# A change to a kernel

A Trainium2 kernel in raw Bass. Each change is traced through the code before it is run; then its result is given, and at the end why.

## The inputs

From the reference program:

~~~python
D_MODEL = 1024
BATCH = 1
SEQ = 256
DEPTH = 2
D_MIX = D_MODEL
SSD_INNER = D_MIX // 2
SSD_HEAD_DIM = 64
SSD_HEADS = SSD_INNER // SSD_HEAD_DIM
SSD_GROUPS = 2
SSD_STATE = 128
SSD_CONV = 4
SSD_CHUNK = 128
SSD_XBC = SSD_INNER + 2 * SSD_GROUPS * SSD_STATE
POOL_WIDTH = D_MIX // 4
POOL_GROUPS = 4
POOL_GROUP_DIM = POOL_WIDTH // POOL_GROUPS
ATTN_WIDTH = D_MIX - SSD_INNER - POOL_WIDTH
ATTN_HEAD_DIM = 64
ATTN_HEADS = ATTN_WIDTH // ATTN_HEAD_DIM
ROPE_DIM = ATTN_HEAD_DIM // 4
ROPE_THETA = 500000.0
MOBA_BLOCK = 256
MOBA_TOPK = 3
MOBA_QCHUNK = 64
D_FF = 2816
RMS_EPS = 1e-6
OFF_Z = 0
OFF_XBC = OFF_Z + SSD_INNER
OFF_DT = OFF_XBC + SSD_XBC
OFF_POOL = OFF_DT + SSD_HEADS
OFF_Q = OFF_POOL + POOL_WIDTH
OFF_K = OFF_Q + ATTN_WIDTH
OFF_V = OFF_K + ATTN_WIDTH
IN_COLS = OFF_V + ATTN_WIDTH
GRID_W = 64
CTX_LEN = 256
HEAD_DIM = 64
N_HEADS_A = 8
N_KV_A = 2
N_HEADS_B = 8
N_KV_B = 2
G_A = N_HEADS_A // N_KV_A
G_B = N_HEADS_B // N_KV_B
QA = N_HEADS_A * HEAD_DIM
def setup_inputs(seed=0):
    out = dict(first_inputs(seed))
    for name, value in second_inputs(seed + 1).items():
        if name != "x":
            out[name + "_2"] = value
    return out
def setup_inputs(seed=0):
    import zlib
    import numpy as np
    out = dict(_drawn_inputs(seed))
    spreads = {}
    factors = {'conv_b': 4.274,
     'ctx_2': 6.201,
     'ada_b_2': 4.182,
     'norm1_g_2': 3.318,
     'norm2_g_2': 3.616,
     'qnorm_a_2': 8.0,
     'knorm_a_2': 8.0,
     'qnorm_b_2': 8.0,
     'knorm_b_2': 8.0,
     'sink_b_2': 8.0}
    for name, (base, spread) in spreads.items():
        noise = np.random.default_rng([zlib.crc32(name.encode()), seed]).standard_normal(out[name].shape)
        drawn = base * np.exp(spread * noise) if base else spread * noise
        out[name] = jnp.asarray(drawn.astype(out[name].dtype))
    for name, factor in factors.items():
        out[name] = (out[name] * factor).astype(out[name].dtype)
    return out
~~~

## The kernel

This version passes the check below. Parts that the changes do not touch are left out, as marked.

~~~python
from contextlib import ExitStack, contextmanager
import numpy as np
import concourse.bass as bass
from concourse import mybir
F32 = mybir.dt.float32
F32R = mybir.dt.float32r
ACT = mybir.ActivationFunctionType
ALU = mybir.AluOpType
AX = mybir.AxisListType.X
P = 128
S = 256
NT = S // P
D = 1024
KD = D // P
DEPTH = 2
# ... lines 16 to 18 left out
FC = 256
FB = FC // P
N1 = F1 // FC
NX = FE // FC
NM = NE * NX
GC = 512
PIECE = 2048
# ... lines 26 to 28 left out
OFF_XBC, OFF_DT, OFF_U, OFF_Q, OFF_K, OFF_V = 512, 1536, 1544, 1800, 2056, 2312
# ... lines 30 to 42 left out
PER_TURN = {'act_ff1': {'a_done': 2,
             'a_free': 2,
# ... lines 45 to 50 left out
 'act_ff2': {'a_done': 2,
             'a_free': 2,
# ... lines 53 to 58 left out
 'act_ffn': {'a_done': 2,
             'a_free': 2,
# ... lines 61 to 66 left out
 'dve_ff1': {'ada_bias0': 16,
# ... lines 68 to 72 left out
             'hi': 6,
# ... lines 74 to 76 left out
 'dve_ff2': {'ada_bias0': 16,
# ... lines 78 to 82 left out
             'hi': 6,
# ... lines 84 to 86 left out
 'dve_ffn': {'hi': 6, 'ht_hi': 2, 'sg0': 2, 'sg1': 2},
# ... lines 88 to 110 left out
        before = dict(self.count)
# ... lines 112 to 147 left out
def build(nc, T, out, mods, kept):
    ctx = ExitStack()
    with ctx:
# ... lines 151 to 158 left out
        sem = Sems()
        raw = sb("raw", [P, 3, PIECE])
        a_hi, a_lo = sb("a_hi", [P, 2, 2, PIECE], F32R), sb("a_lo", [P, 2, 2, PIECE], F32R)
# ... lines 162 to 169 left out
        sg = sb("sg", [P, NT, FC])
        hb = sb("hb", [P, NT, FC])
# ... lines 172 to 232 left out
        crow = [raw[0:1, 2, c * GC:(c + 1) * GC] for c in range(2)]
# ... lines 234 to 289 left out
        before, count_to = rpart(0, P), rpart(P, P)
# ... lines 291 to 295 left out
        above, of_rank, times_id = rpart(432, NE, NE), rpart(496, NE, NE), rpart(560, NE, NE)
        by_expert, by_rank = rpart(624, 4, NE), rpart(656, 4, NE)
        sorted_by = rpart(688, 4, NE, NE)
        slot_gate = rpart(944, 8)
        twice = rpart(952, NT, 2, P // 2)
        onehot = [arena[:, ARENA - i * SLOTS - SLOTS:ARENA - i * SLOTS] for i in range(2)]
        assert e_at // 4 + 2 * SLOTS <= ARENA
        yc_hi, yc_lo = xg_hi[:, :, 0:P], xg_lo[:, :, 0:P]
        a2_hi, a2_lo, b2 = x_lo[:, :, 0:P], x_lo[:, :, P:2 * P], x_hi[:, :, 0:P]
        y2_hi, y2_lo = (x[:].rearrange("p k s -> p (k s)").rearrange("p (i n) -> p i n", n=D) for x in (x_hi, x_lo))
        onehot2 = [h[:].rearrange("p b s -> p (b s)")[:, 0:S] for h in (ht_hi, ht_lo)]
        BH = P // 2
        down_hi, down_lo = (d_hi, e_hi), (d_lo, e_lo)
        raws = [raw[:, 0, :], raw[:, 1, :], raw[:, 2, :], xn[:].rearrange("p t n -> p (t n)")]
        def tall(r):
            i = r - TALL
            return CAPS[i], slice(OFFS[i], OFFS[i] + CAPS[i])
        def summed(r):
            return P if r == LAST else CAPS[r - TALL]
        def banks_of(c):
            return 4 + c % 2, 5 - c % 2
        CONV_UNITS = [1024, 2048, 0, 1536, 2560, 512]
        def pair_of(p):
            return p // 8, p // 4 % 2, p % 4
        PAIRS = 16
        def heads_of(p):
            y, t, g = pair_of(p)
            return slice(t * 16 + y * 8 + 2 * g, t * 16 + y * 8 + 2 * g + 2)
        def values_of(u):
            return u // 4, u // 2 % 2, u % 2, (4 if u >= 14 else 6) + u % 2
        def out_of(n, half=None):
            y, t = n // 2, n % 2
            g0, ng = (0, 4) if half is None else (2 * half, 2)
            return slice(4 * y + g0, 4 * y + g0 + ng), slice(t * P, (t + 1) * P), slice(g0 * P, (g0 + ng) * P)
        XT = ((6, 7, 0, 1), (2, 3, 6, 7))
        def turned_x(t, k):
            return psum[:, XT[t][k // 2], (k % 2) * P:(k % 2) * P + P]
        block = ctx.enter_context(nc.Block())
        def colsof(row):
            return row.rearrange("(k p) -> p k", p=P)
        def kview(w):
            return w.rearrange("(k p) n -> p k n", p=P)
        IN_UNITS = [(OFF_DT, 8), (1024, 512), (512, 512), (OFF_U, 512), (OFF_K, 512), (0, 512)]
        @block.sync
        def _(sp):
            seen = Seen()
            def piece(j, src, dst, free=None):
                free = free or f"split{j}"
                sp.wait_ge(sem[free], seen(free))
                sp.sem_inc(sem["past_wait"], 1)
                sp.dma_start(dst, src).then_inc(sem[f"raw{j}"], 16)
            def plain(w, c0, n):
                v = kview(w)
                for j in range(2):
                    dst = raw[:, j, 0:4 * n].rearrange("p (k n) -> p k n", n=n)
                    piece(j, v[:, 4 * j:4 * j + 4, bass.ds(c0, n)], dst)
            def gate_up(wg, wu, c0, free=None):
                for j, w in enumerate((wg, wu)):
                    piece(j, kview(w)[:, :, bass.ds(c0, FC)],
                          raw[:, j, :].rearrange("p (k n) -> p k n", n=FC), free and f"{free}{j}")
            def down(wd, c0):
                piece(2, wd[bass.ds(c0, FC), :].rearrange("(b p) n -> p b n", p=P),
                      raw[:, 2, :].rearrange("p (b n) -> p b n", n=D))
            def ffn(label, wg, wu, wd, after, ada=None, loaded=False, halved=False, free=None):
                if halved:
                    for j in range(2):
                        sp.wait_ge(sem[f"split{j}"], seen(f"split{j}"))
                        for i, w in enumerate((wg, wu)):
                            sp.dma_start(raw[:, j, i * D:(i + 1) * D].rearrange("p (k n) -> p k n", n=FC),
# ... lines 365 to 370 stand in the diff
                            seen(f"split{j}")
                    gate_up(wg, wu, FC)
                if ada is None:
                    with seen.loop(sp, label, N1 - 2) as i:
                        gate_up(wg, wu, i * FC + 2 * FC)
# ... lines 376 to 381 stand in the diff
                    sp.sem_inc(sem["past_wait"], 1)
                    with seen.loop(sp, label, 4) as i:
                        for q in range(2):
                            sp.wait_ge(sem[f"ada_acc{q}"], seen(f"ada_acc{q}"))
# ... lines 386 to 394 stand in the diff
                down(wd, (N1 - 2) * FC)
                seen("split2")
                after[1]()
            def layer(l):
                W = {k: T[k][l] for k in ("ff1_w_gate", "ff1_w_up", "ff1_w_down", "w_in", "w_out",
                                          "ff2_w_gate", "ff2_w_up", "ff2_w_down")}
                ffn("sp_ff1", W["ff1_w_gate"], W["ff1_w_up"], W["ff1_w_down"],
                    [lambda: plain(W["w_in"], *IN_UNITS[0]), lambda: plain(W["w_in"], *IN_UNITS[1])],
                    ada=(T["ada_w_2"][l], 0, 1), loaded=l > 0, halved=l == 0)
                for u in IN_UNITS[2:]:
                    plain(W["w_in"], *u)
                plain(W["w_out"], 0, GC)
                for c in range(2):
                    for j in range(2):
                        piece(j, kview(T["ada_w_2"][0])[:, 4 * j:4 * j + 4, bass.ds(l * D + c * GC, GC)],
                              raw[:, j, :].rearrange("p (k n) -> p k n", n=GC), f"ctx_used{j}" if c else None)
                seen("xt_psum", 4 * NT if l == 0 else 8 * NT + 7)
                sp.wait_ge(sem["xt_psum"], seen("xt_psum"))
                sp.sem_inc(sem["past_wait"], 1)
                for j in range(2):
                    sp.dma_start(wo_raw[:, j, :].rearrange("p (k n) -> p k n", n=GC),
                                 kview(W["w_out"])[:, 4 * j:4 * j + 4, GC:2 * GC]).then_inc(sem["last_in"], 16)
                if l + 1 < DEPTH:
                    first = [lambda: gate_up(T["ff1_w_gate"][l + 1], T["ff1_w_up"][l + 1], 0),
                             lambda: gate_up(T["ff1_w_gate"][l + 1], T["ff1_w_up"][l + 1], FC)]
                else:
                    first = [lambda: plain(T["attn_w_in_2"][0], 0, GC), lambda: plain(T["attn_w_in_2"][0], GC, GC)]
                ffn("sp_ff2", W["ff2_w_gate"], W["ff2_w_up"], W["ff2_w_down"], first, ada=(T["ada_w_2"][l], 1, 2), free="ctx_used")
            sp.dma_start(res[:], T["x"][0].rearrange("(t p) n -> p t n", p=P)).then_inc(sem["x_in"], 16)
            for l in range(DEPTH):
                layer(l)
            wi = T["attn_w_in_2"][0]
            plain(wi, 2 * GC, GC)
            plain(wi, 512, 256)
            plain(wi, 1280, 256)
            for c in range(2):
                plain(T["attn_w_out_2"][0], c * GC, GC)
            ffn("sp_ffn", T["ffn_w_gate_2"][0], T["ffn_w_up_2"][0], T["ffn_w_down_2"][0],
                [lambda: plain(T["conv_w_in_2"][0], CONV_UNITS[0], GC),
                 lambda: plain(T["conv_w_in_2"][0], CONV_UNITS[1], GC)])
            for c0 in CONV_UNITS[2:]:
                plain(T["conv_w_in_2"][0], c0, GC)
            for c in range(2):
                plain(T["conv_w_out_2"][0], c * GC, GC)
            plain(T["router_w_2"][0], 0, NE)
            mg, mu = T["moe_w_gate_2"][0], T["moe_w_up_2"][0]
            md = T["moe_w_down_2"][0]
            sp.wait_ge(sem["m_rows"], 1)
            for i, x in enumerate((x_hi, x_lo)):
                sp.dma_start(kept[i], f(x[:])).then_inc(sem["x_kept"], 16)
            sp.wait_ge(sem["m_ids"], 1)
            expert = {}
            for n, (what, c) in enumerate(PIECES):
                r, j = ORDER[c]
                if r not in expert:
                    expert[r] = sp.value_load(ids_int[0:1, r:r + 1], min_val=0, max_val=NE - 1)
                if n == FIRST:
                    sp.wait_ge(sem["m_xg"], KD + KD // 2)
                if BEFORE[n] is not None:
                    sp.wait_ge(sem["m_split"], BEFORE[n] + 1)
                to, arrived = raws[HOME[n]], sem[f"m_raw{HOME[n]}"]
                if n < 2:
                    for i, w in enumerate((mg, mu)):
                        sp.dma_start(to[:, i * D:(i + 1) * D].rearrange("p (k n) -> p k n", n=FC),
                                     kview(w[expert[r]])[:, 4 * n:4 * n + 4, 0:FC]).then_inc(arrived, 16)
                    continue
                if what < 2:
                    w = kview((mg, mu)[what][expert[r]])[:, :, j * FC:(j + 1) * FC]
                    sp.dma_start(to.rearrange("p (k n) -> p k n", n=FC), w).then_inc(arrived, 16)
                else:
                    w = md[expert[r]][j * FC:(j + 1) * FC, :].rearrange("(b p) n -> p b n", p=P)
                    sp.dma_start(to.rearrange("p (b n) -> p b n", n=D), w).then_inc(arrived, 16)
            for t in range(NT):
                for h in range(2):
                    cols = slice(h * 512, h * 512 + 512)
                    sp.wait_ge(sem["final"], 2 * t + h + 1)
                    sp.dma_start(out[0, t * P:(t + 1) * P, cols], res[:, t, cols]).then_inc(sem["stored"], 16)
            sp.wait_ge(sem["stored"], 64)
        @block.gpsimd
        def _(pool):
# ... lines 475 to 527 left out
            def pool_branch(l):
                W = T["pool_w"][l]
                pool.wait_ge(sem["uq_out"], seen("uq_out"))
                pool.sem_inc(sem["past_wait"], 1)
                n = PAD + S
                a, b = uw
                src, dst = a, b
                link(nc.gpsimd.tensor_copy(um[:], a[:, :, PAD:n]))
                for g in range(4):
                    w = 1 << g
                    lo = 2 * w - 1
                    link(nc.gpsimd.tensor_tensor(dst[:, :, lo:n], src[:, :, lo:n], src[:, :, lo - w:n - w], ALU.add))
                    rows = slice(64 * (g % 2), 64 * (g % 2) + 64)
                    c = g // 2
                    link(nc.gpsimd.tensor_tensor(pm[rows, c, :], dst[rows, c, PAD:n],
                                                 rcnt[rows, c, :], ALU.mult))
                    src, dst = dst, src
                nc.gpsimd.tensor_tensor(um[:], pm[:], um[:], ALU.subtract).then_inc(sem["pooled"], 1)
            def mixer_loads(l):
                for dst, src in [(convw, T["conv_w"][l].rearrange("j (c p) -> p j c", p=P)),
                                 (convb, T["conv_b"][l].rearrange("(c p) -> p c", p=P)),
                                 (dskip, bc(T["d_skip"][l])), (dtb, T["dt_bias"][l].unsqueeze(1)),
                                 (alog, T["a_log"][l].unsqueeze(1))] + [
                                 (poolw[64 * (g % 2):64 * (g % 2) + 64, g // 2, 64 * (g % 2):64 * (g % 2) + 64],
                                  T["pool_w"][l, g]) for g in range(4)]:
                    pool.dma_start(dst, src, allow_slow_non_contiguous=True).then_inc(sem["mix_par"], 16)
            for l in range(DEPTH):
                if l == 0:
                    gains_in()
                else:
                    columns([(0, colsof(T["ff1_norm_pre"][l]))])
                row(T["ff1_norm_post"][l])
                mixer_loads(l)
                modulation(l, "pool_ada1", 0)
                columns([(0, colsof(T["mix_norm_pre"][l]))])
                row(T["mix_norm_post"][l])
                for c in range(2):
                    pool.dma_start(crow[c], T["ada_b_2"][0][bass.ds(l * D + c * GC, GC)].unsqueeze(0)).then_inc(sem["ctx_bias"], 16)
                pool_branch(l)
                gains_in()
                pool.dma_start(gcol[:, 0, 0:4], colsof(T["ssd_norm"][l]), allow_slow_non_contiguous=True).then_inc(sem["gain"], 16)
                pool.dma_start(gcol[:, 0, 4:6], colsof(T["pool_scale"][l]), allow_slow_non_contiguous=True).then_inc(sem["gain"], 16)
                nc.gpsimd.memset(gcol[:, 0, 6:8], 1.0).then_inc(sem["gain_one"], 1)
                for c in range(2):
                    if c:
                        columns([(0, colsof(T["ff2_norm_pre"][l]))])
                    pool.wait_ge(sem["ctx_row"], seen("ctx_row", 2))
                    pool.sem_inc(sem["past_wait"], 1)
                    pool.dma_start(M[0, 0, bass.ds(l * D + c * GC, GC)].unsqueeze(0), crow[c]).then_inc(sem["ctx_stored"], 16)
                row(T["ff2_norm_post"][l])
                modulation(l, "pool_ada2", 1)
                pool.wait_ge(sem["ctx_stored"], seen("ctx_stored", 32))
            def part(l, r, i):
                return M[l, r, i * D:(i + 1) * D]
            G1, G2 = T["norm1_g_2"], T["norm2_g_2"]
            columns([(0, colsof(G1[0])), (1, colsof(part(0, 1, 0))), (2, colsof(part(0, 1, 1)))])
            row(part(0, 1, 2))
            load(ctxr, T["ctx_2"][0].rearrange("(t p) n -> p t n", p=P), "ctx_in")
            for dst, src in [(before, T["c_before"]), (count_to, T["c_count"]), (band[:], T["c_band"]),
                             (rope2, T["c_rope2"]), (nsink, bc(T["sink_b_2"][0])),
                             (convw2, T["conv_w_2"][0].rearrange("j (c p) -> p j c", p=P))] + [
                             (qkg[:, i, :], bc(T[n][0])) for i, n in enumerate(
                                 ("qnorm_a_2", "qnorm_b_2", "knorm_a_2", "knorm_b_2"))]:
                load(dst, src, "att_in")
            columns([(0, colsof(G1[0])), (1, colsof(part(0, 0, 0))), (2, colsof(part(0, 0, 1)))])
            pool.wait_ge(sem["att_in"], 16 * 10)
            for y in range(2):
                pool.wait_ge(sem["q_out"], y + 1)
                for t in range(NT):
# ... lines 597 to 602 stand in the diff
                row(part(l, 1, i + 2))
                if (l, i) == (1, 0):
                    seen("x_lo", KD)
            pool.wait_ge(sem["x_kept"], 32)
            pool.wait_ge(sem["m_spread_done"], 1)
            for i, x in enumerate((x_hi, x_lo)):
                pool.dma_start(f(x[:]), kept[i]).then_inc(sem["x_back"], 16)
            pool.wait_ge(sem["x_back"], 32)
        @block.tensor
        def _(pe):
            seen = Seen()
            seen.count.update({"raw0": 16, "raw1": 16, "split0": 1, "split1": 1, "split2": 1, "x_lo": 8, "ada_acc0": 1, "ada_acc1": 1})
            pe.sem_inc(sem["a_done"], 2)
            pe.sem_inc(sem["d_done"], 1)
            par = [0]
            def mm3(o, xh, xl, wh, wl, start, last):
                pe.matmul(o, xh, wh, start=start, stop=False, skip_group_check=True)
                pe.matmul(o, xh, wl, start=False, stop=False, skip_group_check=True)
                return pe.matmul(o, xl, wh, start=False, stop=last, skip_group_check=True)
            def keep_busy(bank, n):
                for _ in range(n):
                    pe.matmul(bank[:, 0:P], ident[:], ident[:], start=True, stop=True)
            def split_in():
                for j in range(2):
                    pe.wait_ge(sem[f"split{j}"], seen(f"split{j}"))
            def wview(n):
                b = par[0]
                return [w[:, b, :, 0:4 * n].rearrange("p j (k n) -> p j k n", n=n) for w in (a_hi, a_lo)]
            fresh = [0]
            def x_in(k):
                if fresh[0] and (fresh[0] == 1 or k % 2 == 0):
                    pe.wait_ge(sem["x_lo"], seen("x_lo", fresh[0]))
                if k == KD - 1:
                    fresh[0] = 0
            def turn_rows(t):
                for k in range(KD):
                    if k % (KD // 2) == 0:
                        pe.wait_ge(sem["res_ready"], seen("res_ready"))
                    ins = pe.transpose(turned_x(t, k), res[:, t, k * P:(k + 1) * P], ident[:])
                    if k % 2:
                        ins.then_inc(sem["xt_psum"], 1)
            def gate_up_by_tiles():
                split_in()
                b = par[0]
                for t in range(NT):
                    arrived = ("x_lo0", "x_lo")[t]
                    for k in range(KD):
                        pe.wait_ge(sem[arrived], seen(arrived))
                        wh, wl = (w[:, b, :, k * FC:(k + 1) * FC] for w in (a_hi, a_lo))
                        ins = mm3(psum[:, 4 + t, :].rearrange("p (a n) -> p a n", n=FC),
                                  x_hi[:, k, t * P:(t + 1) * P], x_lo[:, k, t * P:(t + 1) * P],
                                  wh, wl, k == 0, k == KD - 1)
                        if t == 0 and k == 5:
                            turn_rows(1)
                    ins.then_inc(sem["a_done"] if t else sem["gu0"], 1)
                par[0] ^= 1
            HELD = [[v.rearrange("p (k n) -> p k n", n=GC) for v in w] for w in ([h[:] for h in wo_hi], [wo_lo[:, j, :] for j in range(2)])]
            def plain_tok(outs, n, c0=0, w=None, last=True, rows=False, between=None, held=None):
                w = w or n
                wh, wl = held or [[v[:, j] for j in range(2)] for v in wview(n)]
                for t in range(NT):
                    for k in range(KD):
                        x_in(k)
                        if between and t and k == 5:
                            between(0)
                        ins = mm3(outs[t], x_hi[:, k, t * P:(t + 1) * P], x_lo[:, k, t * P:(t + 1) * P],
                                  wh[k // 4][:, k % 4, c0:c0 + w], wl[k // 4][:, k % 4, c0:c0 + w],
                                  k == 0, k == KD - 1)
                    if rows and t == 0:
                        ins.then_inc(sem["y0"], 1)
                if last:
                    ins.then_inc(sem["a_done"], 1)
                    par[0] ^= 0 if held else 1
            def plain_tr(outs, n, last=True):
# ... lines 677 to 685 left out
                if last:
                    ins.then_inc(sem["a_done"], 1)
# ... lines 688 to 690 left out
            def gate_up():
                split_in()
                b = par[0]
                for t in range(NT):
                    for k in range(KD):
                        x_in(k)
                        wh, wl = (w[:, b, :, k * FC:(k + 1) * FC] for w in (a_hi, a_lo))
                        ins = mm3(psum[:, 4 + t, :].rearrange("p (a n) -> p a n", n=FC),
                                  x_hi[:, k, t * P:(t + 1) * P], x_lo[:, k, t * P:(t + 1) * P],
                                  wh, wl, k == 0, k == KD - 1)
                    ins.then_inc(sem["a_done"] if t else sem["gu0"], 1)
# ... lines 702 to 712 left out
            def down(first):
                pe.wait_ge(sem["split2"], seen("split2"))
                pe.wait_ge(sem["ht"], seen("ht"))
                for t in range(NT):
                    ins = down_tile(t, d_hi, d_lo, ht_hi, ht_lo, first, False)
                ins.then_inc(sem["d_done"], 1)
# ... lines 719 to 739 left out
            def first_gate_up():
                for half in range(2):
                    pe.wait_ge(sem[f"split{half}"], seen(f"split{half}"))
                    for t in range(NT):
                        for k in range(4 * half, 4 * half + 4):
                            if t == 0:
                                x_in(k)
                            wh, wl = (w[:, 0, :, k * FC:(k + 1) * FC] for w in (a_hi, a_lo))
                            ins = mm3(psum[:, 4 + t, :].rearrange("p (a n) -> p a n", n=FC),
                                      x_hi[:, k, t * P:(t + 1) * P], x_lo[:, k, t * P:(t + 1) * P],
                                      wh, wl, k == 0, k == KD - 1)
                        if half:
                            ins.then_inc(sem["a_done"] if t else sem["gu0"], 1)
# ... lines 753 to 765 left out
            def ffn(label, n, ada=False, halved=False, by_tiles=False, next_by_tiles=False):
# ... lines 767 to 773 left out
                gate_up(); down(True)
# ... lines 775 to 777 left out
                with seen.loop(pe, label, (n - 3) // 2 - ada):
                    for q in range(2):
                        gate_up(); down(False)
# ... lines 781 to 783 left out
                if ada:
                    gate_up(); down(False); column_sum(1); turn_hidden()
                    gate_up(); down(False); turn_hidden()
                for _ in range((n - 3) % 2):
                    gate_up(); down(False); turn_hidden()
# ... lines 789 to 840 left out
            def moe_gate_up(c):
# ... lines 842 to 849 left out
                for t in range(2 if r < TALL else 1):
                    if t and c:
                        pe.wait_ge(sem["m_ht"], c)
                    for k in range(KD):
# ... lines 854 to 857 left out
                        wh, wl = (w[:, c % 2, :, k * FC:(k + 1) * FC] for w in (a_hi, a_lo))
                        o = psum[0:rows, banks_of(c)[t], :].rearrange("p (a n) -> p a n", n=FC)
# ... lines 860 to 971 left out
            def mixer():
# ... lines 973 to 986 left out
                def z_tile(t):
# ... lines 988 to 991 left out
                    if t:
                        ins.then_inc(sem["a_done"], 1)
                        par[0] ^= 1
                def context(c, bank):
                    if c == 0:
                        for j in range(2):
                            seen(f"raw{j}", 16 * (N1 + len(IN_UNITS) + 1))
                    for j in range(2):
                        pe.wait_ge(sem[f"raw{j}"], seen(f"raw{j}", 16))
                        for k in range(4):
                            ins = pe.matmul(bank[32 * k:32 * k + 32, :], cs[:, 4 * j + k, 0:1].broadcast_to([P, 32]),
                                            raw[:, j, k * GC:(k + 1) * GC], start=j == 0, stop=j == 1)
                        ins.then_inc(sem[f"ctx_used{j}"], 1)
                    if c:
                        for j in range(2):
                            seen(f"raw{j}", 16 * N1)
# ... lines 1008 to 1097 left out
            for l in range(DEPTH):
# ... lines 1099 to 1101 left out
                ffn("pe_ff1", N1, True, l == 0, l > 0)
                seen("res_ready", 2 * NT)
                to_x(16); mixer()
                ffn("pe_ff2", N1, True, by_tiles=True, next_by_tiles=l + 1 < DEPTH)
# ... lines 1106 to 1154 left out
            event("q_split2"); event("q_split2"); event("q_split2")
# ... lines 1156 to 1175 left out
            to_x(20); ffn("pe_ffn", N1)
# ... lines 1177 to 1192 left out
        def _(act):
            seen = Seen()
            seen.count.update({"a_done": 2, "y_done": 1, "raw0": 16, "raw1": 16})
# ... lines 1196 to 1203 left out
            def unit():
                act.wait_ge(sem["a_done"], seen("a_done"))
            def unit_skip():
                seen("a_done")
            def split_piece(j, n=PIECE, early=0):
                if j == 0:
                    act.wait_ge(sem["a_done"], seen("a_free") - early)
                act.wait_ge(sem[f"raw{j}"], seen(f"raw{j}", 16))
                go(a_hi[:, par[0], j, 0:n], raw[:, j, 0:n], ACT.Copy).then_inc(sem["hi"], 1)
                par[0] ^= j
            def split_a(n=PIECE):
                split_piece(0, n)
                split_piece(1, n)
            def split_half(j):
                if j == 0:
                    seen("a_free")
                act.wait_ge(sem[f"raw{j}"], seen(f"raw{j}", 16))
                go(a_hi[:, 0, :, j * D:(j + 1) * D], raw[:, j, :].rearrange("p (i n) -> p i n", n=D), ACT.Copy).then_inc(sem["hi"], 1)
                par[0] ^= j
            def split_d():
                act.wait_ge(sem["d_done"], seen("d_free"))
                act.wait_ge(sem["raw2"], seen("raw2", 16))
                go(d_hi[:], raw[:, 2, :], ACT.Copy).then_inc(sem["hi"], 1)
# ... lines 1227 to 1229 left out
            def silu(t, scaled):
                go(sg[:, t, :], psum[:, 4 + t, 0:FC], ACT.Silu, scale=xscale[:, t:t + 1] if scaled else 1.0).then_inc(sem[f"sg{t}"], 1)
            def period(u, ahead, last=False, scaled=False):
# ... lines 1233 to 1240 left out
                if last:
                    seen("d_free")
                    act.wait_ge(sem["last_in"], seen("last_in", 16))
                    go(w2_hi[:], xn[:].rearrange("p t n -> p (t n)"), ACT.Copy).then_inc(sem["hi"], 1)
                unit()
                silu(1, scaled)
            def ffn(label, n, nxt, split=False, scaled=False, by_tiles=False):
# ... lines 1248 to 1255 left out
                for t in range(NT):
# ... lines 1257 to 1259 left out
                    if t == 0 and not by_tiles:
                        split_piece(0)
# ... lines 1262 to 1281 left out
            def passage(wait, mean_of=None, piece=False):
                for t in range(NT):
# ... lines 1284 to 1288 left out
                    if t == 0:
                        if piece:
                            split_piece(1)
# ... lines 1292 to 1334 left out
            def passage_by_tiles(mean_of, wait, of_mixer):
# ... lines 1336 to 1345 left out
                split_piece(0, early=1 if of_mixer else 0)
# ... lines 1347 to 1355 left out
                split_piece(1)
# ... lines 1357 to 1365 left out
            def mixer():
# ... lines 1367 to 1396 left out
                for j in range(2):
                    seen(f"raw{j}", 32)
# ... lines 1399 to 1431 left out
                seen("a_free")
                act.wait_ge(sem["last_in"], seen("last_in", 32))
                for j in range(2):
                    go(wo_hi[j][:], wo_raw[:, j, :], ACT.Copy).then_inc(sem["hi"], 1)
            act.wait_ge(sem["pool_zero"], 8)
            table(ACT.Sqrt)
            for l in range(DEPTH):
# ... lines 1439 to 1446 left out
                ffn("act_ff1", N1, 4 * 8, l > 0, l > 0)
                passage(ffn_done(N1), D / 4, True)
                to_x(False); mixer()
                split_piece(0, early=1)
                split_piece(1)
                passage_by_tiles(D, unit, True)
                ffn("act_ff2", N1, PIECE, True, True, l + 1 < DEPTH)
                if l + 1 < DEPTH:
                    passage_by_tiles(D / 4, lambda: act.wait_ge(sem["d_done"], seen("y_done", N1)), False)
            passage(ffn_done(N1), D / 4, True)
            q5 = qq.rearrange("p t (y g v d) -> p t y v g d", y=2, v=2, d=64)
            def heads(ap):
                return ap.rearrange("p (g d) -> p g d", d=64)
            to_x()
            act.wait_ge(sem["ctx_in"], 16)
            pre_norm(lambda t: ctxr[:, t, :], lambda t: None)
            unit()
            for t in range(NT):
                for v in range(2):
                    ins = go(q5[:, t, 0, v], heads(psum[:, 4 + t, v * 256:(v + 1) * 256]), ACT.Copy)
            ins.then_inc(sem["heads_out"], 1)
            act.wait_ge(sem["heads_out"], 1)
            qsq3 = qsq.rearrange("p (t n) -> p t n", t=NT)
            go(qsq3[:, :, 0:512], qq[:, :, 0:512], ACT.Square).then_inc(sem["q_out"], 1)
            split_a()
            unit()
            go(kk[:, 2:4, 0:P], psum[:, 6:8, 0:P], ACT.Copy)
            go(vk[:, 2:4, 0:P], psum[:, 6:8, P:2 * P], ACT.Copy)
            for t in range(NT):
                ins = go(q5[:, t, 1, 0], heads(psum[:, 6 + t, 256:512]), ACT.Copy)
            ins.then_inc(sem["heads_out"], 1)
            split_a(4 * 256)
            unit()
            to_x()
            split_a(4 * 256)
            for t in range(NT):
                go(q5[:, t, 1, 1], heads(psum[:, 4 + t, 0:256]), ACT.Copy)
            go(vk[:, 2:4, P:2 * P], psum[:, 4:6, 384:512], ACT.Copy)
            link(go(kk[:, 2:4, P:2 * P], psum[:, 4:6, 256:384], ACT.Copy))
            go(qsq3[:, :, 512:1024], qq[:, :, 512:1024], ACT.Square).then_inc(sem["q_out"], 1)
            go(ksq[:, 512:1024], kk[:, 2:4, :].rearrange("p t n -> p (t n)"), ACT.Square).then_inc(sem["squares"], 1)
            event("sum_ready")
            go(rms, rms, ACT.Sqrt, scale=1.0 / 64, bias=epsc[:, 0:1]).then_inc(sem["head_root"], 1)
            for y, b in ((0, 6), (1, 0)):
                unit()
                ins = go(kk[:, 0:2, y * P:(y + 1) * P], psum[:, b:b + 2, 0:P], ACT.Copy)
                go(vk[:, 0:2, y * P:(y + 1) * P], psum[:, b:b + 2, P:2 * P], ACT.Copy).then_inc(sem["heads_out"], 1)
            link(ins)
            go(ksq[:, 0:512], kk[:, 0:2, :].rearrange("p t n -> p (t n)"), ACT.Square).then_inc(sem["squares"], 1)
            event("sum_ready")
            go(ctx_rms, ctx_rms, ACT.Sqrt, scale=1.0 / 64, bias=epsc[:, 0:1]).then_inc(sem["head_root"], 1)
            table(ACT.Exp)
            event("qk2_psum")
            blocks = psum[:, 0:4, :].rearrange("p b (h s) -> p (b h) s", s=S)
            go(x_hi[:, 0:4, :], blocks[:, 0:4], ACT.Copy).then_inc(sem["qk_hi2"], 1)
            go(x_hi[:, 4:8, :], blocks[:, 4:8], ACT.Copy).then_inc(sem["qk_hi2"], 1)
            event("qk2_psum")
            go(k_hi, psum[:, 4:6, :], ACT.Copy).then_inc(sem["qk_hi2"], 1)
            def exps(p):
                act.wait_ge(sem["amax"], 4 * DEPTH + p + 1)
                h = heads_of(p)
                for v in range(2):
                    n = 2 * p + v
                    go(prob2[p % 2][:, v, :], psum[:, 2 * (p % 2) + v, :], ACT.Exp, scale=rms[:, h][:, v:v + 1], bias=sm2[:, 1, n:n + 1],
                       accum_out=sm2[:, 2, n:n + 1]).then_inc(sem["probs2"], 1)
                if pair_of(p)[0]:
                    go(sm2[:, 0, 2 * p:2 * p + 2], sm2[:, 0, 2 * p:2 * p + 2], ACT.Exp).then_inc(sem["sink_exp"], 1)
            def turned_probs(p):
                y, t, g = pair_of(p)
                n = p // 4
                for v in range(2):
                    act.wait_ge(sem["pT2_psum"], 2 * p + v + 1)
                    if n > 1 and g == 0:
                        act.wait_ge(sem["pv2_psum"], 2 * (n - 2) + 2)
                    go(pT2[n % 2][v][:, :, g * P:(g + 1) * P], psum[:, 4 + v, :].rearrange("p (j q) -> p j q", q=P), ACT.Copy
                       ).then_inc(sem["pT2"], 1)
            def values_out(n, half=None):
                k, q, at = out_of(n, half)
                act.wait_ge(sem["pv2_psum"], 2 * n + (1 if half == 0 else 2))
                go(out_t[64:P, k, q], psum[64:P, 5 if half else 7, at].rearrange("p (g q) -> p g q", q=P), ACT.Copy).then_inc(sem["out_v1"], 1)
            def out_hi(k, done):
# ... lines 1528 to 1539 stand in the diff
                if p in (11, 13):
                    out_hi(p - 11, 2)
            table(ACT.Sqrt)
            for half in range(2):
                values_out(3, half)
                out_hi(4 + 2 * half, 4 + half)
            unit()
            split_a()
            unit()
            passage(None); to_x(); table(ACT.Silu); ffn("act_ffn", N1, PIECE)
            passage(None, None, True); to_x()
            for half in range(2):
                if half:
                    split_a()
                unit()
                go(cg, psum[:, 4 + 2 * half:6 + 2 * half, :].rearrange("p b (h s) -> p (b h) s", s=S), ACT.Copy).then_inc(sem["cg"], 1)
                split_a(); unit()
                split_a(); unit()
                if half == 0:
                    event("cg_used")
            event("mixed_conv")
            for k in range(KD):
                go(x_hi[:, k, :], mod[:, k, :], ACT.Copy).then_inc(sem["x_hi"], 1)
            split_a()
            unit()
            split_a(4 * NE)
            unit()
            passage(None); to_x()
            unit()
            event("top2")
            go(lg[:, 6, :, 0:1], lg[:, 6, :, 0:1], ACT.Exp).then_inc(sem["top2_exp"], 1)
            table(ACT.Silu)
            def hi(n):
                what, c = PIECES[n]
                act.wait_ge(sem[f"m_raw{HOME[n]}"], RAW_AT[n])
                if what < 2:
                    if c > 1:
                        act.wait_ge(sem["m_half"], HALVES[c - 1])
                    to = a_hi[:, c % 2, what, :]
                else:
                    if c > 1:
                        act.wait_ge(sem["m_down"], c - 1)
                    if c == 1:
                        act.wait_ge(sem["m_xg_lo"], KD + KD // 2)
                    to = down_hi[c % 2][:]
                of = raws[HOME[n]]
                if n < 2:
                    to, of = a_hi[:, 0, :, n * D:(n + 1) * D], of.rearrange("p (i n) -> p i n", n=D)
                go(to, of, ACT.Copy).then_inc(sem["m_hi"], 1)
            def gathered2(pair):
                act.wait_ge(sem["m_xg"], pair + 1)
                for k in (2 * pair, 2 * pair + 1):
                    of = psum[:, k // 2, (k % 2) * S:(k % 2) * S + P + BH]
                    go(a2_hi[:, k, :], of[:, 0:P], ACT.Identity, bias=gcol[:, 1, k:k + 1], scale=gcol[:, 3, k:k + 1])
                    ins = go(b2[:, k, 0:BH], of[:, P:P + BH], ACT.Identity, bias=gcol[:, 1, k:k + 1], scale=gcol[:, 3, k:k + 1])
                ins.then_inc(sem["m_xg_hi"], 1)
            def gathered(k):
                act.wait_ge(sem["m_xg"], KD // 2 + k + 1)
                bank = k % 3
                go(xg_hi[:, k, :], psum[:, bank, 0:PLAIN], ACT.Identity, bias=gcol[:, 1, k:k + 1],
                   scale=gcol[:, 3, k:k + 1])
                go(x_both[:, k, 0:P // 2], psum[:, bank, PLAIN:SLOTS], ACT.Identity, bias=gcol[:, 1, k:k + 1],
                   scale=gcol[:, 3, k:k + 1]).then_inc(sem["m_xg_hi"], 1)
            act.wait_ge(sem["x_kept"], 32)
            gathered2(0)
            gathered2(1)
            hi(0)
            gathered2(2)
            hi(1)
# ... lines 1609 to 1621 left out
            def moe_silu(c, t):
# ... lines 1623 to 1632 left out
                go(sg[0:rows, t, :], psum[0:rows, banks_of(c)[t], 0:FC], ACT.Silu).then_inc(sem["m_sg"], 1)
# ... lines 1634 to 1656 left out
            for c in range(NM):
# ... lines 1658 to 1662 left out
                if c + 1 < NM:
                    hi(n)
                if two:
                    moe_silu(c, 0)
                if c + 1 < NM:
                    hi(n + 1)
# ... lines 1669 to 1672 left out
                hi(n)
# ... lines 1674 to 1676 left out
        def _(dve):
            seen = Seen()
            seen.count.update({"a_done": 2, "y_done": 1})
# ... lines 1680 to 1695 left out
            def unit():
                dve.wait_ge(sem["a_done"], seen("a_done"))
            def unit_skip(n=1):
                seen("a_done", n)
            def split_piece(j, n=PIECE):
                event("hi")
                V.tensor_tensor(a_lo[:, par[0], j, 0:n], raw[:, j, 0:n], f(a_hi[:, par[0], j, 0:n]),
                                ALU.subtract).then_inc(sem[f"split{j}"], 1)
                par[0] ^= j
            def split_a(n=PIECE):
                split_piece(0, n)
                split_piece(1, n)
            def split_half(j):
                event("hi")
                h, o = (w[:, 0, :, j * D:(j + 1) * D] for w in (a_hi, a_lo))
                V.tensor_tensor(o, raw[:, j, :].rearrange("p (i n) -> p i n", n=D), f(h), ALU.subtract).then_inc(sem[f"split{j}"], 1)
                par[0] ^= j
            def split_d():
                event("hi")
                V.tensor_tensor(d_lo[:], raw[:, 2, :], f(d_hi[:]), ALU.subtract).then_inc(sem["split2"], 1)
# ... lines 1716 to 1719 left out
            def hidden(t, scale):
                event(f"sg{t}")
                up = psum[:, 4 + t, FC:2 * FC]
# ... lines 1723 to 1726 left out
            def period(u, ahead, scale=None, ada=None, last=False):
# ... lines 1728 to 1734 left out
                if last:
                    event("hi")
# ... lines 1737 to 1753 left out
            def ffn(label, n, nxt, scale=None, ada=False, split=False, by_tiles=False):
# ... lines 1755 to 1762 left out
                for t in range(NT):
# ... lines 1764 to 1767 left out
                    if t == 0 and not by_tiles:
                        split_piece(0)
# ... lines 1770 to 1816 left out
            def passage(wait, eps=None, piece=False, n_gain=1):
                event("gain_row", 16)
                column_scale(n_gain)
                for t in range(NT):
# ... lines 1821 to 1840 left out
                    if t == 0 and piece:
                        split_piece(1)
# ... lines 1843 to 1863 left out
            def passage_by_tiles(eps, wait, of_mixer):
# ... lines 1865 to 1879 left out
                split_piece(0)
# ... lines 1881 to 1893 left out
                split_piece(1)
# ... lines 1895 to 1898 left out
            def mixer():
# ... lines 1900 to 2018 left out
                for j in range(2):
                    event("hi")
# ... lines 2021 to 2027 left out
            for l in range(DEPTH):
# ... lines 2029 to 2036 left out
                ffn("dve_ff1", N1, 4 * 8, by_row if l else None, ada=True, split=l > 0)
                passage(ffn_done(N1), 4 * EPS, True)
# ... lines 2039 to 2041 left out
                ffn("dve_ff2", N1, PIECE, by_row, ada=True, split=True, by_tiles=l + 1 < DEPTH)
                if l + 1 < DEPTH:
                    passage_by_tiles(4 * EPS, lambda: dve.wait_ge(sem["d_done"], seen("y_done", N1)), False)
            passage(ffn_done(N1), 4 * EPS, True, 3)
# ... lines 2046 to 2103 left out
            for y in range(2):
                event("qk_hi2")
                V.tensor_tensor(x_lo[:, 4 * y:4 * y + 4, :], blocks[:, 4 * y:4 * y + 4], f(x_hi[:, 4 * y:4 * y + 4, :]),
                                ALU.subtract).then_inc(sem["q_split2"], 1)
            event("qk_hi2")
            V.tensor_tensor(k_lo, psum[:, 4:6, :], f(k_hi), ALU.subtract).then_inc(sem["q_split2"], 1)
            def maxima(p):
                y, t, g = pair_of(p)
                c = slice(2 * p, 2 * p + 2)
                dve.wait_ge(sem["scores"], 4 * DEPTH + p + 1)
# ... lines 2114 to 2140 left out
            for p in range(PAIRS):
# ... lines 2142 to 2144 left out
                if p in (2, 4, 7, 9):
                    split_piece(int(p in (4, 9)))
# ... lines 2147 to 2156 left out
            to_x(3); ffn("dve_ffn", N1, PIECE)
            passage(ffn_done(N1), None, True, 3)
# ... lines 2159 to 2230 left out
            def piece_lo(n):
                what, c = PIECES[n]
                dve.wait_ge(sem["m_hi"], n + 1)
                h, o = (a_hi[:, c % 2, what, :], a_lo[:, c % 2, what, :]) if what < 2 else (down_hi[c % 2][:], down_lo[c % 2][:])
                of = raws[HOME[n]]
                if n < 2:
                    h, o = (w[:, 0, :, n * D:(n + 1) * D] for w in (a_hi, a_lo))
# ... lines 2238 to 2300 left out
            def moe_hidden(c, t):
# ... lines 2302 to 2318 left out
                V.scalar_tensor_tensor(hb[0:rows, t, :], sg[0:rows, t, :], g, psum[0:rows, banks_of(c)[t], FC:2 * FC],
# ... lines 2320 to 2404 left out
def kernel(**inputs):
# ... lines 2406 to 2418 left out
    mods = nc.dram_tensor("mods", (DEPTH, 2, ADA), F32).ap()
# ... lines 2420 to 2423 left out
~~~

## The check

Each version is built for the chip and then run in the instruction-level simulator with its race detector on. The run must end, and the outputs must be finite and agree with the reference within bounds. A version can fail by a data race, a semaphore race, a deadlock, NaN or inf, wrong values, a read of memory that it has not written, or a refusal by the build. The simulator fills memory that was never written with NaN and refuses most reads of bytes that still belong to an earlier tile.

## Change 1, to the kernel above

~~~diff
--- before.py
+++ after.py
@@ -365,6 +365,8 @@
                                          kview(w)[:, 4 * j:4 * j + 4, 0:FC]).then_inc(sem[f"raw{j}"], 16)
                     gate_up(wg, wu, FC)
                 elif not loaded:
+                    if free:
+                        sp.wait_ge(sem["last_in"], seen("last_in", 32))
                     gate_up(wg, wu, 0, free)
                     if free:
                         for j in range(2):
@@ -376,6 +378,7 @@
                         down(wd, i * FC)
                 else:
                     gate_up(wg, wu, 2 * FC)
+                    down(wd, 0)
                     if ada[1]:
                         sp.wait_ge(sem["ctx_stored"], seen("ctx_stored", 32))
                     sp.wait_ge(sem["res_ready"], seen("res_ready", ada[2] * 2 * NT))
@@ -386,9 +389,8 @@
                             sp.sem_inc(sem["past_wait"], 1)
                             sp.dma_start(adaw[:, q], kview(ada[0])[:, :, bass.ds(i * 2 * AC + (ada[1] * 8 + q) * AC, AC)]
                                          ).then_inc(sem[f"ada_in{q}"], 16)
-                            down(wd, i * 2 * FC + q * FC)
                             gate_up(wg, wu, i * 2 * FC + (3 + q) * FC)
-                    down(wd, (N1 - 3) * FC)
+                            down(wd, i * 2 * FC + (1 + q) * FC)
                 sp.dma_start(xn[:].rearrange("p t n -> p (t n)").rearrange("p (b n) -> p b n", n=D),
                              wd[(N1 - 1) * FC:N1 * FC, :].rearrange("(b p) n -> p b n", p=P)).then_inc(sem["last_in"], 16)
                 after[0]()
@@ -597,6 +599,13 @@
                     q = qq[:, t, y * 512:(y + 1) * 512].rearrange("p (h d) -> p h d", d=64)
                     ins = nc.gpsimd.tensor_tensor(q, q, qkg[:, y:y + 1, :].broadcast_to([P, 8, 64]), ALU.mult)
                 ins.then_inc(sem["q_gained"], 1)
+            UNITS = DEPTH * (2 * N1 + len(IN_UNITS) + 2) + 5
+            pool.wait_ge(sem["q_split2"], 3)
+            for n in range(2):
+                pool.wait_ge(sem["a_done"], UNITS + n + 1)
+                for j in range(2):
+                    pool.wait_ge(sem[f"raw{j}"], 16 * (UNITS + DEPTH + 2 + n))
+                    nc.gpsimd.tensor_copy(a_hi[:, 1 - n, j, :], raw[:, j, :]).then_inc(sem["hi"], 1)
             gains_in()
             for l, i, g in ((0, 3, G2), (1, 0, G1), (1, 3, G2)):
                 columns([(0, colsof(g[l])), (1, colsof(part(l, 1, i))), (2, colsof(part(l, 1, i + 1)))])
@@ -1528,12 +1537,13 @@
                 act.wait_ge(sem["out_v1"], done)
                 act.wait_ge(sem["out_v0"], done)
                 go(x_hi[:, k:k + 2, :], out_t[:, k:k + 2, :], ACT.Copy).then_inc(sem["x_hi"], 2)
+            for j in range(2):
+                seen(f"raw{j}", 32)
+            seen("a_free"); seen("a_free")
             exps(0)
             for p in range(PAIRS):
                 if p + 1 < PAIRS:
                     exps(p + 1)
-                if p in (1, 3, 6, 8):
-                    split_piece(int(p in (3, 8)))
                 turned_probs(p)
                 if p > 4 and p % 4 == 1:
                     values_out(p // 4 - 1)
~~~

### Trace

1. Hunks in order.
 - Hunk 1: `ffn` on sync gets `sp.wait_ge(sem["last_in"], seen("last_in", 32))` before the first gate/up load when `free` is set (ff2 only).
 - Hunk 2: `down(wd, 0)` is placed after `gate_up(wg, wu, 2 * FC)` and before the `ctx_stored` wait. It touches `raw[:, 2, :]`, `raw2` and `split2`.
 - Hunk 3: in the loop the gate/up load comes before the down load, whose row becomes `(1 + q) * FC` on from `i * 2 * FC`. The trailing `down(wd, (N1 - 3) * FC)` goes.
 - Hunk 4: gpsimd waits on `q_split2`, `a_done` and `raw{j}`, then copies `raw` into `a_hi[:, 1 - n, j, :]` and increments `hi`, four times.
 - Hunk 5: scalar loses four `split_piece` calls and advances its counts of `raw{j}` and `a_free` instead.

2. Hunks 2 and 3, the set of down blocks. N1 is FE-like 2816/256 = 11 if F1 is D_FF; its line is left out, but `seen.loop(sp, label, 4)` with two per trip fits 11. Before: the loop gave blocks 0..7, then 8, then 9 through `(N1 - 2)`, and 10 into `xn`. After: block 0, then trip i=0 gives 1 and 2, a middle trip i=2 gives 5 and 6, and i=3 gives 7 and 8. Then come 9 and 10. The set and order of blocks are kept. Gate/up goes 3,4 to 9,10, as before. Every consumer counts `split2` and `raw2` per block, so no count shifts.

3. Could the new order in the loop deadlock? In trip 0, q=0, `gate_up` block 3 waits for the split of block 2, and down block 1 waits for the split of block 0. Down 0 is already issued, so splitting block 2 does not need a load queued behind block 3. Down 1 is issued after block 3's load, whose wait needs the split of block 2 into an `a_hi` buffer that gate/up unit 0 has freed. Unit 0 needs no down block. This closes for the first trip; the exact period order on scalar (lines 1233 to 1240) is left out.

4. Hunk 4, the counts. Units per layer that use `a_done`: 2·11 + 6 + 2 = 30, so UNITS = 65. Loads per `raw{j}`: 11 + 6 + 1 + 2 (context) + 11 = 31 a layer, 62, plus one extra 16 for the halved first pair, plus five attention input units, gives 68. The first `attn_w_out_2` load brings 69, and 65 + 2 + 2 + 0 = 69. The second is 70, which also matches. Scalar's `a_free` starts at zero against an `a_done` preloaded by 2; 58 splits, two held units and five more make 65, so the next value is 66 = UNITS + 1. The values agree.

5. Which half of `a_hi`? Prior splits that flip `par` number 58 + 5 = 63, an odd count, so the next buffer is 1, then 0. `1 - n` gives 1 then 0. Vector's `split_piece` still flips its own `par` at p = 4 and 9, so it reads the same half.

6. Does `hi` now have two incrementing engines at once? Scalar's last `hi` before this is `split_a(4 * 256)`, consumed by vector before PE's last q/k work, and the wait `q_split2 >= 3` on gpsimd follows it. Scalar's next `hi` follows `unit()` after the pair loop, which needs PE to use the output weights, hence vector's split, hence gpsimd's copies. The operands are SBUF float32 into float32r, with no PSUM, which GpSimd could not touch. The scalar counts, two of 16 on each `raw{j}` and two `a_free`, match the removed work. This hunk holds on the printed lines.

7. Hunk 1, the value. Sync never called `seen("last_in")` before, so in layer 0 the wait is for 32. Increments so far: 16 from ff1's `xn` load and 2 × 16 from the two `wo_raw` loads, so 48 in all. Scalar's own tally is 16 + 32 = 48. The wait at 32 is therefore met with only half of the `wo_raw` bytes reported, by whichever of the two transfers lands first or by a mix. The DMA page of the Trainium skill warns of this: two DMAs in flight sharing one semaphore make an intermediate count say nothing of which has landed. In layer 1 the wait is for 64, which layer 0 already supplied. So the wait does not do what its 32 suggests. Nothing printed relies on it for ordering bytes, since scalar waits for 48 itself. It could be reported as a semaphore race in layer 0.

8. Hunk 2, what else lives in `raw[:, 2, :]`? `crow = [raw[0:1, 2, c * GC:(c + 1) * GC] for c in range(2)]` is partition 0, columns 0 to 1023. Gpsimd loads the bias there, waits for `ctx_row`, and issues `pool.dma_start(M[...], crow[c]).then_inc(sem["ctx_stored"], 16)`. So each store reads those bytes. In ff2 the first down load writes all 2048 columns of `raw[:, 2, :]`. Earlier, `sp.wait_ge(sem["ctx_stored"], seen("ctx_stored", 32))` stood before every down load of ff2. Now `down(wd, 0)` is issued first, held only by `split2`.

9. Does `split2` or an earlier wait order it after the stores? The `split2` value awaited belongs to the last block of ff1, split before the bias rows were ever loaded. `gate_up(wg, wu, 0, free)` waits for `ctx_used0/1`, incremented by PE when it has read `raw[:, 0:2]`, before vector can produce the row. `gate_up(.., FC)` and `gate_up(.., 2 * FC)` wait for `split0/1` of the two preceding pairs. These may show that vector has passed the context row. They say nothing of the c=1 gpsimd DMA that reads `crow[1]`. Its completion is reported through `ctx_stored`, awaited by sync after the new load and by gpsimd after `modulation(l, "pool_ada2", 1)`. For c=0, the `columns` call between the stores adds no completion wait on `ctx_stored` in the printed lines.

10. Could queue order help? The store is on gpsimd's queue and the down load on sync's. The Trainium skill's DMA page says that nothing orders DMAs across the 16 engines and that only the full completion count shows a transfer finished. So the store's read of `raw[0:1, 2, 512:1024]` and the write by `down(wd, 0)` have no order. By time the store likely ran long before, so values could come out right, but a check of ordering sees an unordered read and write. It occurs in both layers.

11. Weighing. Counts and parity of the moved attention splits hold. Two faults stand: the `last_in` wait at 32 of 48 in layer 0, met first in program order but harmless to bytes and perhaps not reported; and the overwrite of `crow` by the hoisted down load, whose guard now comes one instruction too late on every schedule. The forecast is a data race between the context-row store and the first down load of ff2, with a semaphore race on `last_in` as the second possibility.

Verdict before the run: it fails with a data race (chance of passing: 12 in 100).

### Result

The version failed with a semaphore race.

~~~text
SemaphoreRace: SP (I-228) waits for semaphore $113 last_in >= 32, which can be met by SP (I-224) (incremented it to 32) and also by SP (I-225) (incremented it to 48): on hardware the wait may pass after either.
~~~

## Trying a fix

Step 7 found the reported fault: SP's `last_in >= 32` counts two of the three transfers before layer 0's ff2. I-224 raises it to 32 and I-225 to 48. SP must also count each `xn` load, giving 48, then 112 in layer 1. Steps 8 to 10 name another fault: `down(wd, 0)` must follow the `ctx_stored` wait.

~~~diff
--- before.py
+++ after.py
@@ -379,7 +379,7 @@
                 else:
                     gate_up(wg, wu, 2 * FC)
-                    down(wd, 0)
                     if ada[1]:
                         sp.wait_ge(sem["ctx_stored"], seen("ctx_stored", 32))
+                    down(wd, 0)
                     sp.wait_ge(sem["res_ready"], seen("res_ready", ada[2] * 2 * NT))
                     sp.sem_inc(sem["past_wait"], 1)
@@ -394,4 +394,5 @@
                 sp.dma_start(xn[:].rearrange("p t n -> p (t n)").rearrange("p (b n) -> p b n", n=D),
                              wd[(N1 - 1) * FC:N1 * FC, :].rearrange("(b p) n -> p b n", p=P)).then_inc(sem["last_in"], 16)
+                seen("last_in", 16)
                 after[0]()
                 down(wd, (N1 - 2) * FC)
~~~

The waits become 48 and 112, the full totals before each ff2, so no smaller set of transfers can meet them, and those transfers are already issued. The first down load now follows both bias-row stores and still precedes the `res_ready` wait and the loop. The order of down blocks is unchanged. The remaining risk is a further fault in the GpSimd splits or the reordered loop, whose partners partly lie in left-out lines; a pass is likelier than not. Chance of passing: 77 in 100.

The patched version passed the check.

The run confirms that the wait on `last_in` now holds for every transfer issued before it, which cures the fault; the patched version was not run on a chip. Moving `down(wd, 0)` below the `ctx_stored` wait puts that load back behind the wait in ff2; in ff1, which has no such wait, its place is unchanged. No run tested that move alone, so the race on `crow` is argued, not shown.

## Why change 1 failed

An increment that a wait did not count is safe when it is ordered after the wait, or after the increments that the wait counted. The second `wo_raw` transfer is ordered after neither, being in flight beside the first. Before the change sync had no wait on `last_in`, so no such question arose there.

On a chip the wait could pass before `wo_raw` had landed. No printed line after it on sync relies on that, and scalar waits for 48 itself. What memory `wo_raw` occupies is left out, so actual harm is unclear.

The trace in hindsight. Step 7 had the arithmetic and the right page, then ended with "It could be reported as a semaphore race". Step 11 ranked it below the other fault as "harmless to bytes and perhaps not reported".

That assumed the checker needs a damaged byte. The check's own list names a semaphore race as a failure, apart from a data race. The ambiguous wait is there on every schedule, and it stands before `gate_up(wg, wu, 0, free)`, hence before the hoisted `down(wd, 0)` of ff2. Step 11 itself called it "met first in program order".

The data race of steps 8 to 10 was not reported by any run: the first run stopped earlier, and the patched version has `down(wd, 0)` after the `ctx_stored` wait.

To carry over. When a wait is added on a semaphore, add up every increment that may come before it, those its engine never counted included. The wait may leave an increment out where that increment is ordered after the wait, or after the increments that the wait counts. A value that either of two DMAs in flight can be the one to meet is a fault under this checker even if no byte depends on it.
